# A change to a kernel

A Trainium2 kernel in raw Bass. Each change is traced through the code before it is run; then its result is given, and at the end why.

## The inputs

From the reference program:

~~~python
D_MODEL = 1024
BATCH = 1
SEQ = 256
DEPTH = 1
CHUNK = 64
GMLP_BLOCK = 128
GMLP_GROUPS = 4
GMLP_WIDTH = D_MODEL
GMLP_GROUP_DIM = GMLP_WIDTH // GMLP_GROUPS
SB_HEADS = 16
SB_HEAD_DIM = 64
SB_WIDTH = SB_HEADS * SB_HEAD_DIM
SB_QBLOCK = 128
D_FF = 2816
N_BRANCHES = 2
D_IN = 2 * GMLP_WIDTH + 3 * SB_WIDTH + N_BRANCHES * D_MODEL
EPS = 1e-6
DEPTH_2 = 2
N_HEADS = 16
HEAD_DIM = D_MODEL // N_HEADS
D_FF_2 = 4 * D_MODEL
N_A_LAYERS = DEPTH_2 // 2
N_B_LAYERS = DEPTH_2 - N_A_LAYERS
MOBA_BLOCK = 256
MOBA_TOPK = 3
MOBA_Q_CHUNK = 16
FOX_Q_BLOCK = 128
RMS_EPS = 1e-6
NEG_INF = -1e30
_drawn_inputs = setup_inputs
def setup_inputs(seed=0):
    out = dict(first_inputs(seed))
    for name, value in second_inputs(seed + 1).items():
        if name != "x":
            out[name + "_2"] = value
    return out
def setup_inputs(seed=0):
    import zlib
    import numpy as np
    out = dict(_drawn_inputs(seed))
    spreads = {}
    factors = {'b_gate': 5.164,
     'gmlp_ln_g': 4.17,
     'gmlp_ln_b': 3.738,
     'ff2_norm': 2.975,
     'attn_norm_2': 8.0,
     'kv_norm_2': 8.0,
     'mlp_norm_2': 3.553,
     'final_norm_2': 2.854}
    for name, (base, spread) in spreads.items():
        noise = np.random.default_rng([zlib.crc32(name.encode()), seed]).standard_normal(out[name].shape)
        drawn = base * np.exp(spread * noise) if base else spread * noise
        out[name] = __import__('jax').numpy.asarray(drawn.astype(out[name].dtype))
    for name, factor in factors.items():
        out[name] = (out[name] * factor).astype(out[name].dtype)
    return out
~~~

## The kernel

This version passes the check below. Parts that the changes do not touch are left out, as marked.

~~~python
from contextlib import ExitStack
import numpy as np
import concourse.bass as bass
from concourse import mybir
from concourse.alu_op_type import AluOpType as ALU
ACT = mybir.ActivationFunctionType
F32 = mybir.dt.float32
F32R = mybir.dt.float32r
BF16 = mybir.dt.bfloat16
I32 = mybir.dt.int32
AX_X = mybir.AxisListType.X
ds = bass.ds
P = 128
D = 1024
KT = D // P
TOK = 2
S = TOK * P
HEADS = 16
DH = 64
PAIRS = HEADS // 2
FF = 2816
FFC = 256
MLPC = 512
N_FF = FF // FFC
N_MLP = 4 * D // MLPC
GROUPS = 4
GD = D // GROUPS
CHUNK = 64
EPS = 1e-6
# ... lines 30 to 36 stand in the diff
OUT_ORDER = ((0, 0), (0, 1), (0, 2), (1, 0), (0, 3), (1, 1), (1, 2), (1, 3))
PROJ_SEMS = lambda chunks: {"pj_done": 2 * chunks}
TR = lambda sets: {"tr_ready": 4, "tr_hi": 8 * sets, "tr_lo": 8 * sets}
STAT = {"ms_done": 2, "rms_done": 2, "rstd_done": 2}
ROOT = {"ms_done": 2, "rms_done": 1, "rstd_done": 1}
def ff_sems(n):
    return {"up_done": 3 * n, "g_done": 4 * n, "nrm_done": 2 * n, "act_done": n, "h_done": n, "ht_hi": n, "ht_lo": n,
            "diag_done": 1, "rbc_ready": 1, "rbc_done": 1, "x_done": 4, "units": RING * n}
def mlp_sems(n):
    return {"up_done": 3 * n, "g_done": 4 * n, "h_done": 2 * n, "ht_hi": 2 * n, "ht_lo": 2 * n, "x_done": 4,
            "units": RING * n}
def att_sems(extra):
    return {"diag_done": 1, "rbc_ready": 1, "rbc_done": 1, "vall_done": 4, "v_done": PAIRS, "qt_done": PAIRS,
            "kt_done": PAIRS, "z_ready": HEADS, "r_ready": HEADS, "w_done": HEADS, "y_ready": PAIRS,
            "y_hi": PAIRS, "y_lo": PAIRS, "units": RING + 2 * PAIRS, **extra}
STICK = {"abs_done": HEADS, "exp_done": HEADS, "ln_done": HEADS, "sp_done": HEADS, "spm_done": HEADS,
         "wm_done": HEADS}
SOFT = {"bias_done": HEADS, "sm_done": HEADS, "p_done": HEADS, "rs_done": HEADS, "pn_done": HEADS}
PHASES = [
    ("turn_ff1", TR(1)), ("stat_ff1", STAT), ("ff1", ff_sems(N_FF)),
    ("turn_mix", TR(1)), ("stat_mix", ROOT), ("stick", att_sems(STICK)),
    ("a_in", {**PROJ_SEMS(4), "units": 16}), ("gates", {**PROJ_SEMS(4), "units": 16}),
    ("branch_b", {**PROJ_SEMS(2), "units": 8}), ("turn_a", TR(1)), ("branch_a", {**PROJ_SEMS(2), "units": 8}),
    ("turn_m", TR(1)), ("w_out", {"units": 8, "x_done": 4}),
    ("turn_ff2", TR(1)), ("stat_ff2", STAT), ("ff2", ff_sems(N_FF)),
# ... lines 62 to 82 left out
def unit_shapes():
    shapes = []
    for name, adds in PHASES:
        n = adds.get("units", 0)
        if name in ("ff1", "ff2"):
            shapes += [(1024, 2)] * 4
            for c in range(N_FF):
                shapes += ([(1024, 2)] * 4 if c < N_FF - 1 else []) + [(512, 1)] * 4
        elif name in ("stick", "moba", "fox"):
            shapes += [(1024, 1)] * (RING + 2 * PAIRS)
# ... lines 93 to 97 left out
def landed_value(c, i):
    def upto(u):
        return sum(16 * UNIT[v][1] for v in range(u % RAW, u + 1, RAW))
    if isinstance(i, int) and i == 0:
        return upto(c)
    return upto(c) + (upto(c + RING) - upto(c)) * i
def two_blocks(nc, x_in, ff1_norm, ff1_w_gate, ff1_w_up, ff1_w_down, mix_norm, w_in, b_gate, gmlp_ln_g,
               gmlp_ln_b, gmlp_w_s, gmlp_b_s, w_branch_a, w_branch_b, w_out, ff2_norm, ff2_w_gate, ff2_w_up,
               ff2_w_down, final_norm, attn_norm_2, moba_w_qkv_2, fox_w_q_2, w_o_2, kv_norm_2, w_kv_2, w_f_2,
               b_f_2, mlp_norm_2, w_up_2, w_down_2, final_norm_2, out):
    ctx = ExitStack()
    with ctx:
        def sb(name, shape, dt=F32, scope=ctx):
            return scope.enter_context(nc.sbuf_tensor(name, shape, dt))
        def sem(name):
            return ctx.enter_context(nc.semaphore(name))
        raw = sb("raw", [P, RAW, WIDE])
        w_hi = sb("w_hi", [P, RING, WIDE], F32R)
        w_lo = sb("w_lo", [P, RING, WIDE], F32R)
        x = sb("x", [P, TOK, D])
        side = sb("side", [P, TOK, D])
# ... lines 119 to 124 left out
        work = [sb(f"work{n}", [P, 2, 512]) for n in range(3)]
# ... lines 126 to 129 left out
        row_gain = sb("row_gain", [P, D])
# ... lines 131 to 137 left out
        diag = work[1][:, :, 0:P]
# ... lines 139 to 145 left out
        rstd_sq = sb("rstd_sq", [P, 2])
        ms_half = sb("ms_half", [P, 2])
        mx = sb("mx", [P, 2, 2])
        rsum = sb("rsum", [P, 2, 2])
        rinv = sb("rinv", [P, 2, 2])
# ... lines 151 to 157 stand in the diff
        ln_rstd = sb("ln_rstd", [P, TOK * GROUPS], scope=one)
        one.close()
        two = ctx.enter_context(ExitStack())
        xq_hi = sb("xq_hi", [P, KT, S], F32R, scope=two)
        xq_lo = sb("xq_lo", [P, KT, S], F32R, scope=two)
        dist = sb("dist", [P, 3 * P], scope=two)
        nslope = sb("nslope", [P, HEADS], scope=two)
        bias = sb("bias", [P, 2, 2, 3 * P], scope=two)
        dist_i = bias[:, 0, 0, :].bitcast(I32)
        wf = sb("wf", [P, KT, HEADS], scope=two)
        wf_hi = sb("wf_hi", [P, KT, HEADS], F32R, scope=two)
        wf_lo = sb("wf_lo", [P, KT, HEADS], F32R, scope=two)
        bf = sb("bf", [HEADS, 1], scope=two)
# ... lines 171 to 178 stand in the diff
        q_bank, k_bank, rbc_bank = bank[0], bank[1], bank[4]
        def y_bank(phase, pr):
            return bank[4] if phase == "stick" and pr == PAIRS - 1 else bank[3]
        landed = [sem(f"landed{n}") for n in range(RAW)]
        s = {name: sem(name) for name in (
            "hi_ready", "lo_ready", "used",
            "x_in", "rows_in", "gain_in", "gain_ready", "gain_cols", "gain_prod", "gain_in2", "blk1_in", "ws_ready", "wst_done",
            "ws_in", "pool_turns", "sp_turns", "const_done", "const2_done", "gate_in", "wf_in", "row2_in", "zero_done",
            "ms_done", "rms_done", "rstd_done", "rprod_done", "half_done", "diag_done", "rbc_ready", "rbc_done", "vall_done", "tr_ready", "tr_hi", "tr_lo",
            "up_done", "g_done", "nrm_done", "act_done", "h_done", "ht_hi", "ht_lo", "x_done", "rsq_done",
            "qt_done", "kt_done", "v_done", "z_ready", "r_ready",
            "abs_done", "exp_done", "ln_done", "sp_done", "spm_done", "w_done", "wm_done",
            "y_ready", "y_hi", "y_lo", "bias_done", "sm_done", "p_done", "rs_done", "pn_done",
            "pj_done", "gelu_done", "gate_done", "bn_done", "bna_done", "lns_done", "lnr_done", "ln_done2",
# ... lines 193 to 198 stand in the diff
        qkv_moba = [tiles(moba_w_qkv_2[0])[:, :, n * D:(n + 1) * D] for n in range(3)]
        kv = tiles(w_kv_2)
        qkv_fox = [tiles(fox_w_q_2[0]), kv[:, :, 0:D], kv[:, :, D:2 * D]]
        qkv_stick = [win[:, :, (2 + n) * D:(3 + n) * D] for n in range(3)]
        wo = [tiles(w_o_2[n]) for n in range(2)]
# ... lines 204 to 211 left out
        def consumed(eng, c, i=0):
            eng.wait_ge(s["used"], RING + c + 1 + RING * i)
        block = ctx.enter_context(nc.Block())
        @block.sync
        def _(sp):
            def room(c, i):
                sp.wait_ge(s["lo_ready"], RING + c - RAW + 1 + RING * i)
            def send(c, i, dst, src):
                sp.dma_start(dst, src).then_inc(landed[c % RAW], 16)
            def slot(c, k, w):
                return raw[:, c % RAW, 0:w].rearrange("p (k n) -> p k n", k=k)
            def small_loads():
                rows = [mix_norm[0:1], ff2_norm[0:1], attn_norm_2[0:1], attn_norm_2[1:2],
                        mlp_norm_2[0:1], mlp_norm_2[1:2], kv_norm_2.rearrange("(a n) -> a n", a=1)]
                for n, g in enumerate(rows):
                    sp.dma_start(gain_rows[8 * n + 8:8 * n + 16, :], g.rearrange("a (k p) -> (a k) p", p=P))\
                        .then_inc(s["rows_in"], 16)
                sp.dma_start(gain_rows[64:68, :], gmlp_b_s[0]).then_inc(s["rows_in"], 16)
                sp.dma_start(gain_rows[68:76, :], final_norm.rearrange("(k p) -> k p", p=P))\
                    .then_inc(s["rows_in"], 16)
                sp.dma_start(ws, gmlp_w_s[0].rearrange("g t s -> t g s")).then_inc(s["ws_in"], 16)
            def ff_units(phase, w_gate, w_up, w_down, after_first=None):
                b = at(phase, "units")
                wg, wu, wd = tiles(w_gate[0]), tiles(w_up[0]), tiles(w_down[0])
                def gate_up(c, i, chunk):
                    for j in range(4):
                        room(c + j, i)
                        for half, w in enumerate((wg, wu)):
                            send(c + j, i, slot(c + j, 2, 1024)[:, :, half * FFC:(half + 1) * FFC],
                                 w[:, 2 * j:2 * j + 2, ds(chunk * FFC, FFC)])
                def down(c, i, chunk):
                    for j in range(4):
                        room(c + j, i)
                        send(c + j, i, slot(c + j, 1, 512),
                             wd[:, ds(2 * chunk + j % 2, 1), (j // 2) * 512:(j // 2) * 512 + 512])
                gate_up(b, 0, 0)
                if after_first:
                    after_first()
                for i in range(0, N_FF - 1):
                    gate_up(b + 4, i, i + 1)
                    down(b + 8, i, i)
                down(b + RING * N_FF - 4, 0, N_FF - 1)
            def mlp_units(phase, w_up, w_down):
                b = at(phase, "units")
                wu, wd = tiles(w_up), tiles(w_down)
                def up(c, i, chunk):
                    for j in range(4):
                        room(c + j, i)
                        send(c + j, i, slot(c + j, 2, 1024), wu[:, 2 * j:2 * j + 2, ds(chunk * MLPC, MLPC)])
                def down(c, i, chunk):
                    for j in range(4):
                        room(c + j, i)
                        send(c + j, i, slot(c + j, 2, 1024),
                             wd[:, ds(4 * chunk + 2 * (j % 2), 2), (j // 2) * 512:(j // 2) * 512 + 512])
                up(b, 0, 0)
                for i in range(0, N_MLP - 1):
# ... lines 268 to 273 stand in the diff
                    for n, w in enumerate((q_w, k_w)):
                        room(u + n, 0)
                        send(u + n, 0, slot(u + n, 8, 1024), w[:, :, ds(pr * P, P)])
                def values(first, e):
                    for j in range(4):
                        u = first + j
                        room(u, 0)
                        send(u, 0, slot(u, 2, 1024), v_w[:, 2 * j:2 * j + 2, e * 512:(e + 1) * 512])
                values(b, 0)
                pair(b + 4, 0)
# ... lines 284 to 289 stand in the diff
                    for e in range(2):
                        for j in range(4):
                            c = b + 4 * e + j
                            room(c, i)
                            if n > 1 and e == 0 and j == 0:
                                sp.sem_inc(s["sp_turns"], 1)
                            send(c, i, slot(c, 2, 1024), w[:, 2 * j:2 * j + 2, ds(first + 512 * e, 512)])
                if n == 1:
                    body(0, 0)
# ... lines 299 to 304 stand in the diff
                    room(c, 0)
                    send(c, 0, slot(c, 2, 1024), w[:, 2 * j:2 * j + 2, e * 512:(e + 1) * 512])
            sp.dma_start(x[:, 0, :], x_in[0, 0:P, :]).then_inc(s["x_in"], 16)
            ff_units("ff1", ff1_w_gate, ff1_w_up, ff1_w_down, small_loads)
            att_units("stick", *qkv_stick)
            proj_units("a_in", win, lambda i: D - D * i)
            proj_units("gates", win, lambda i: 5 * D + D * i)
# ... lines 312 to 321 left out
            for tok in range(TOK):
                sp.wait_ge(s["second_out"], tok + 1)
                sp.dma_start(out[0, tok * P:(tok + 1) * P, 512:D], side[:, tok, 512:D]).then_inc(s["stored"], 16)
            sp.wait_ge(s["stored"], 32 * TOK)
        @block.gpsimd
        def _(pool):
# ... lines 328 to 335 left out
                                     pattern=[[-1, P]], channel_multiplier=1))
            const(pool.memset(ones[:], 1.0))
            const(pool.memset(nones[:], -1.0))
            const(pool.affine_select(out=tri[:], in_=ones[:], compare_op=ALU.is_ge, fill=0.0, base=0,
# ... lines 340 to 366 stand in the diff
                    pool.wait_ge(s["sm_done"], at(phase, "sm_done") + 2 * pr - 2)
                for h in range(2):
                    n, v = 2 * pr + h, bias[:, pr % 2, h, :]
                    if phase == "moba":
                        pool.tensor_scalar(v, dist[:], nslope[:, n:n + 1], None, ALU.mult)\
                            .then_inc(s["bias_done"], 1)
# ... lines 373 to 381 stand in the diff
                            u = v[:, t * P:(2 * t + 1) * P]
                            ins = pool.affine_select(out=u, in_=u, compare_op=ALU.is_ge, fill=NEG, base=t * P,
# ... lines 384 to 389 stand in the diff
                if old:
                    pool.wait_ge(s["y_ready"], own + pr - 1)
                    pool.sem_inc(s["pool_turns"], 1)
                else:
                    pool.wait_ge(s["y_ready"], own)
                    pool.wait_ge(s["vall_done"], at(phase, "vall_done") + 4)
                pool.tensor_copy(vn[:, e, :, :], side[:, :, ds(pr * P, P)]).then_inc(s["v_done"], 1)
                if phase != "stick":
                    return
                for h in range(2):
                    pool.wait_ge(s["sp_done"], 2 * pr + h + 1)
                    pool.sem_inc(s["pool_turns"], 1)
                    causal(work[1], h).then_inc(s["spm_done"], 1)
                if pr:
                    weights(pr - 1)
            def weights(pr):
                for h in range(2):
                    pool.wait_ge(s["w_done"], 2 * pr + h + 1)
                    pool.sem_inc(s["pool_turns"], 1)
                    causal(work[2], h).then_inc(s["wm_done"], 1)
            def pairs(phase):
                if phase == "fox":
                    pool.wait_ge(s["cn_done"], 1)
                if phase != "stick":
# ... lines 414 to 417 left out
                for i in range(1, PAIRS // 2):
                    for e in range(2):
                        if phase != "stick":
                            biases(phase, 2 * i + e)
# ... lines 422 to 446 stand in the diff
                const(pool.iota(dist_i[:, t:t + P + base], pattern=[[-1, P + base]], base=base,
                                channel_multiplier=1), "const2_done")
            const(pool.tensor_copy(dist[:], dist_i[:]), "const2_done")
            for t, base in ((0, 0), (P, P)):
# ... lines 451 to 453 left out
            for h in range(HEADS):
                const(pool.memset(nslope[:, h:h + 1], -float(np.float32(2.0 ** (-8.0 * (h + 1) / HEADS)))),
# ... lines 456 to 458 left out
            normalized("ff2", N_FF)
            pool.wait_ge(s["x_done"], at("stat_moba", "x_done"))
            pool.dma_start(row_gain[:], final_norm_2.rearrange("(a n) -> a n", a=1).broadcast_to([P, D]))\
# ... lines 462 to 469 left out
        @block.scalar
        def _(act):
            act.dma_start(gain_rows[0:8, :], ff1_norm.rearrange("a (k p) -> (a k) p", p=P))\
                .then_inc(s["gain_in"], 16)
            act.dma_start(x[:, 1, :], x_in[0, P:2 * P, :]).then_inc(s["x_in"], 16)
            act.preload_act_table_set("sqrt_and_others")
            def hi(c, i=0):
                if c >= UNITS:
                    return
                w = UNIT[c][0]
                act.wait_ge(landed[c % RAW], landed_value(c, i))
                act.wait_ge(s["used"], c + 1 + RING * i)
                act.activation(w_hi[:, c % RING, 0:w], raw[:, c % RAW, 0:w], ACT.Copy).then_inc(s["hi_ready"], 1)
            def stat(phase, ready=None):
                if ready is None:
                    act.preload_act_table_set("sqrt_and_others")
                for tok in range(TOK):
# ... lines 487 to 490 left out
                    act.activation(work[2][:].rearrange("p a b -> p (a b)"), x[:, tok, :], ACT.Square,
# ... lines 492 to 495 left out
            def inverse_root(phase, dst=rstd):
                act.wait_ge(s["x_done"], at(phase, "x_done"))
                for tok in range(TOK):
                    act.activation(work[2][:].rearrange("p a b -> p (a b)"), x[:, tok, :], ACT.Square,
# ... lines 500 to 503 left out
                act.activation(dst[:], rms[:], ACT.Exp, scale=-0.5).then_inc(s["rstd_done"], 1)
            def turned(phase, half, sets):
                banks = turn_banks(phase, half)
                for b in range(2):
                    act.wait_ge(s["tr_ready"], at(phase, "tr_ready") + 2 * half + b + 1)
                    for k in range(4 * half + 2 * b, 4 * half + 2 * b + 2):
                        for dst, g in sets:
                            src = banks[b][:, (k % 2) * S:(k % 2 + 1) * S]
                            scale = 1.0 if g is None else gain[:, 8 * g + k:8 * g + k + 1]
                            act.activation(dst[:, k, :], src, ACT.Copy, scale=scale).then_inc(s["tr_hi"], 1)
            def ffn(phase, n, stats):
                b, gated = at(phase, "units"), phase in ("ff1", "ff2")
                parts = 1 if gated else 2
                def chunk(c, m, before=lambda: None):
# ... lines 518 to 522 left out
                    if gated:
# ... lines 524 to 527 left out
                        act.activation(work[2][:, 0, :], work[1][:, 0, :], ACT.Silu).then_inc(s["act_done"], 1)
# ... lines 529 to 531 left out
                    if m > 1:
                        consumed(act, c + 3 - RING)
                    for t in range(parts):
                        act.wait_ge(s["h_done"], at(phase, "h_done") + parts * m + t + 1)
                        src = work[2][:, 1, :] if gated else work[1][:, t, :]
# ... lines 537 to 543 left out
            def attention(phase, soft, turn_b, stats):
# ... lines 545 to 574 left out
                def second_part(pr, e):
                    if pr:
                        act.wait_ge(s["y_ready"], at(phase, "y_ready") + pr)
                    for h in range(2):
                        act.wait_ge(s["r_ready"], hp + 2 * pr + h + 1)
# ... lines 580 to 582 left out
                def y_part(pr):
                    act.wait_ge(s["y_ready"], at(phase, "y_ready") + pr + 1)
                    act.activation(yt_hi[:, ds(pr, 1), :], y_bank(phase, pr)[:, 0:S], ACT.Copy).then_inc(s["y_hi"], 1)
# ... lines 586 to 609 left out
                if phase == "fox":
# ... lines 611 to 614 left out
                    act.activation(fe, fz, ACT.Abs, bias=bf[:]).then_inc(s["fabs_done"], 1)
                    act.wait_ge(s["fabs_done"], 1)
                    act.activation(fe, fe, ACT.Exp, scale=-1.0).then_inc(s["fexp_done"], 1)
                    act.wait_ge(s["fexp_done"], 1)
                    act.activation(fe, fe, ACT.Ln, bias=1.0).then_inc(s["fln_done"], 1)
# ... lines 620 to 683 left out
            def sigmoid(m, e, c, i):
                for tok in range(TOK):
                    act.wait_ge(s["pj_done"], at("gates", "pj_done") + 2 * m + tok + 1)
# ... lines 687 to 703 left out
            ffn("ff1", N_FF, lambda: stat("stat_ff1", lambda: act.wait_ge(s["x_in"], 32)))
# ... lines 705 to 729 left out
            ffn("ff2", N_FF, lambda: stat("stat_ff2"))
# ... lines 731 to 749 left out
            first, second = slice(0, 512), slice(512, D)
            for tok in range(TOK):
                act.wait_ge(s["x_done"], at("mlp1", "x_done") + tok + 1)
                act.activation(work[2][:, tok, :], x[:, tok, first], ACT.Square, scale=1.0 / 32.0,
# ... lines 754 to 758 left out
            for tok in range(TOK):
                act.wait_ge(s["x_done"], at("mlp1", "x_done") + 2 + tok + 1)
                act.activation(work[2][:, tok, :], x[:, tok, second], ACT.Square, scale=1.0 / 32.0,
# ... lines 762 to 767 left out
                act.activation(side[:, tok, first], x[:, tok, first], ACT.Copy, scale=rstd_f[:, tok:tok + 1])\
                    .then_inc(s["first_out"], 1)
                act.wait_ge(s["first_out"], tok + 1)
                act.dma_start(out[0, tok * P:(tok + 1) * P, first], side[:, tok, first]).then_inc(s["stored"], 16)
        @block.vector
        def _(dve):
            def lo(c, i=0):
                if c >= UNITS:
                    return
                w = UNIT[c][0]
                dve.wait_ge(s["hi_ready"], c + 1 + RING * i)
                dve.tensor_tensor(w_lo[:, c % RING, 0:w], raw[:, c % RAW, 0:w],
                                  w_hi[:, c % RING, 0:w].bitcast(F32), ALU.subtract).then_inc(s["lo_ready"], 1)
            def root(phase, dst=rstd):
                for tok in range(TOK):
                    dve.wait_ge(s["rms_done"], at(phase, "rms_done") + tok + 1)
                    dve.reciprocal(dst[:, tok:tok + 1], rms[:, tok:tok + 1]).then_inc(s["rstd_done"], 1)
            def scaled(tok):
                dve.scalar_tensor_tensor(x[:, tok, :], x[:, tok, :], rstd_f[:, tok:tok + 1], row_gain[:],
                                         ALU.mult, ALU.mult).then_inc(s["x_done"], 1)
# ... lines 788 to 793 left out
            def turned(phase, half, sets):
                banks = turn_banks(phase, half)
                for b in range(2):
                    dve.wait_ge(s["tr_hi"], at(phase, "tr_hi") + len(sets) * (4 * half + 2 * b + 2))
                    for k in range(4 * half + 2 * b, 4 * half + 2 * b + 2):
                        for low, high, g in sets:
# ... lines 800 to 803 left out
                            else:
                                dve.scalar_tensor_tensor(low[:, k, :], src, gain[:, 8 * g + k:8 * g + k + 1],
                                                         high[:, k, :].bitcast(F32), ALU.mult, ALU.subtract)\
                                    .then_inc(s["tr_lo"], 1)
            def ffn(phase, n, stats, ahead=lambda: None):
                b, gated = at(phase, "units"), phase in ("ff1", "ff2")
                def chunk(c, m, before=lambda: None):
# ... lines 811 to 814 left out
                    for q in range(4):
# ... lines 816 to 819 left out
                        dve.tensor_reduce(work[0][:, q // 2, (q % 2) * S:(q % 2 + 1) * S],
                                          up_banks(m)[q][:].rearrange("p (a b) -> p b a", a=2), AX_X, ALU.add)\
                            .then_inc(s["g_done"], 1)
                        if gated and m == n - 1 and q % 2:
                            dve.wait_ge(s["g_done"], at(phase, "g_done") + 4 * m + q + 1)
                            dve.tensor_tensor(work[1][:, q // 2, :].rearrange("p (a b) -> p a b", a=2),
                                              work[0][:, q // 2, :].rearrange("p (a b) -> p a b", a=2),
                                              rbc[:].unsqueeze(1).broadcast_to([P, 2, S]), ALU.mult)\
                                .then_inc(s["nrm_done"], 1)
                    lo(c + 7)
                    if gated:
                        dve.wait_ge(s["act_done"], at(phase, "act_done") + m + 1)
                        dve.wait_ge(s["nrm_done"], at(phase, "nrm_done") + 2 * m + 2)
                        dve.tensor_tensor(work[2][:, 1, :], work[2][:, 0, :], work[1][:, 1, :], ALU.mult)\
                            .then_inc(s["h_done"], 1)
                    else:
                        for t in range(2):
                            dve.wait_ge(s["g_done"], at(phase, "g_done") + 4 * m + 2 * t + 2)
                            dve.scalar_tensor_tensor(work[1][:, t, :], work[0][:, t, :], 0.0, work[0][:, t, :],
                                                     ALU.max, ALU.mult).then_inc(s["h_done"], 1)
# ... lines 840 to 859 left out
            def squared_root(phase):
                root(phase)
                dve.wait_ge(s["rstd_done"], at(phase, "rstd_done") + 2)
                dve.tensor_tensor(rstd_sq[:], rstd[:], rstd[:], ALU.mult).then_inc(s["rsq_done"], 1)
            def add_half(phase, scale, half, last_unit):
                consumed(dve, last_unit)
                first = 2 * half if phase in ("ff1", "ff2", "mlp0", "mlp1") else 4 * half
# ... lines 867 to 876 left out
            def attention(phase, kind, turn_b, stats):
# ... lines 878 to 880 left out
                def q_evac(c, e, src=q_bank):
                    consumed(dve, c)
                    dve.scalar_tensor_tensor(qt[:, e, :], src[:, 0:S], float(DH) ** -0.5, rbc[:],
                                             ALU.mult, ALU.mult).then_inc(s["qt_done"], 1)
                def k_evac(c, e, src=k_bank):
                    consumed(dve, c + 1)
                    dve.tensor_tensor(kt[:, e, :], src[:, 0:S], rbc[:], ALU.mult).then_inc(s["kt_done"], 1)
# ... lines 888 to 898 left out
                def second_part(pr):
                    e = pr % 2
                    for h in range(2):
                        if kind == "stick":
                            dve.wait_ge(s["ln_done"], own + 2 * pr + h + 1)
                            dve.scalar_tensor_tensor(work[1][:, h, 0:3 * P], bank[4 + 2 * e + h][:, 0:3 * P], 0.0,
                                                     work[0][:, h, 0:3 * P], ALU.max, ALU.add)\
                                .then_inc(s["sp_done"], 1)
# ... lines 907 to 914 left out
                def y_part(pr):
                    dve.wait_ge(s["y_hi"], at(phase, "y_hi") + pr + 1)
                    dve.tensor_tensor(yt_lo[:, ds(pr, 1), :], y_bank(phase, pr)[:, 0:S],
                                      yt_hi[:, ds(pr, 1), :].bitcast(F32), ALU.subtract).then_inc(s["y_lo"], 1)
# ... lines 919 to 941 left out
                if kind == "fox":
                    dve.wait_ge(s["rbc_done"], at(phase, "rbc_done") + 1)
                    dve.wait_ge(s["f_ready"], 1)
                    dve.tensor_tensor(fz, bank[5][0:HEADS, 0:S], rbc[0:HEADS, :], ALU.mult).then_inc(s["fz_done"], 1)
                    dve.wait_ge(s["fz_done"], 1)
                    dve.tensor_scalar(fm, fz, bf[:], 0.0, ALU.add, ALU.min).then_inc(s["fm_done"], 1)
                    dve.wait_ge(s["fm_done"], 1)
                    dve.wait_ge(s["fln_done"], 1)
                    dve.tensor_tensor(logft, fm, fe, ALU.subtract).then_inc(s["logft_done"], 1)
# ... lines 951 to 953 left out
                    dve.tensor_copy(flat(logf[:]), bank[5][:, S:S + TOK * HEADS]).then_inc(s["logf_done"], 1)
                    lo(b + 8)
                    dve.wait_ge(s["c_ready"], 1)
                    dve.tensor_copy(ct[:], bank[5][0:HEADS, 0:S]).then_inc(s["ct_done"], 1)
# ... lines 958 to 1012 left out
            def gate_bias(m, e, c, i):
                for tok in range(TOK):
                    consumed(dve, c, i)
                    g = gates[:, tok, ds(m * 512, 512)]
                    dve.scalar_tensor_tensor(g, bank[2 * e + tok][:], rstd[:, tok:tok + 1], g,
                                             ALU.mult, ALU.add).then_inc(s["pj_done"], 1)
            def gated(phase, half):
                def evac(m, e, c, i):
                    for tok in range(TOK):
# ... lines 1022 to 1024 left out
                        if half:
                            dve.tensor_tensor(v, bank[2 * e + tok][:], g, ALU.mult).then_inc(s["pj_done"], 1)
                        else:
                            t = work[1][:, tok, :]
                            dve.tensor_tensor(t, bank[2 * e + tok][:], g, ALU.mult).then_inc(s["pj_done"], 1)
                            dve.wait_ge(s["pj_done"], at(phase, "pj_done") + 2 * m + tok + 1)
                            dve.tensor_tensor(v, v, t, ALU.add).then_inc(s["m_done"], 1)
# ... lines 1032 to 1044 left out
            dve.sem_inc(s["lo_ready"], RING)
# ... lines 1046 to 1056 left out
            def small_copies():
# ... lines 1058 to 1065 left out
                dve.tensor_tensor(gain[:, 80:88], gain[:, 68:76], gain[:, 24:32], ALU.mult).then_inc(s["gain_prod"], 1)
# ... lines 1067 to 1071 left out
            for n in range(TOK * GROUPS):
                tok, g = divmod(n, GROUPS)
                dve.wait_ge(s["pj_done"], at("a_in", "pj_done") + 4)
# ... lines 1075 to 1086 left out
            dve.wait_ge(s["gate_in"], 64)
            chunks("gates", gate_bias)
            for n in range(TOK * GROUPS):
# ... lines 1090 to 1093 left out
                dve.scalar_tensor_tensor(u, bank[4 + 2 * tok + g // 2][:, (g % 2) * GD:(g % 2 + 1) * GD],
                                         gain[:, 64 + g:65 + g], u, ALU.add, ALU.mult).then_inc(s["ya_done"], 1)
# ... lines 1096 to 1136 left out
            def two_roots():
                dve.wait_ge(s["gain_in2"], 16)
# ... lines 1139 to 1142 left out
                dve.tensor_tensor(rstd[:], rstd[:], rstd_f[:], ALU.mult).then_inc(s["rprod_done"], 1)
            dve.wait_ge(s["const2_done"], 5 + HEADS)
# ... lines 1145 to 1158 left out
            first, second = slice(0, 512), slice(512, D)
# ... lines 1160 to 1183 left out
        def _(pe):
            def ready(c, i=0):
                pe.wait_ge(s["lo_ready"], RING + c + 1 + RING * i)
# ... lines 1187 to 1190 left out
            def slot(c, k, w):
                return [buf[:, c % RING, 0:w].rearrange("p (k n) -> p k n", k=k) for buf in (w_hi, w_lo)]
# ... lines 1193 to 1225 left out
            def token_rows(phase):
                pe.wait_ge(s["diag_done"], at(phase, "diag_done") + 1)
                dst = bank[7] if phase in ("ff1", "ff2") else rbc_bank
# ... lines 1229 to 1231 left out
            def ffn(phase, turn_phase, n, start, end, third=lambda: None, opening=lambda: None):
# ... lines 1233 to 1276 left out
                def last_down(c, m):
                    def unit(j, toks):
                        half = j // 2
                        w = slot(c + j, 2, 1024)
                        for tok in toks:
                            for k in range(2):
                                row = (j % 2) * 2 + k
# ... lines 1284 to 1297 left out
                def down(c, m, last):
                    for j in range(4):
# ... lines 1300 to 1306 left out
                        for k in range(n_k):
                            row = (j % 2) * n_k + k
# ... lines 1309 to 1327 left out
            def attention(phase, kind, turn_phase, turn_b, fill):
# ... lines 1329 to 1335 left out
                def project(c, n, half, banks=(q_bank, k_bank)):
                    if half == 0:
                        ready(c + n)
                    dst, src = banks[n], (xq, xkv)[n]
# ... lines 1340 to 1349 left out
                def scores(pr, e):
# ... lines 1351 to 1353 left out
                    for h in range(2):
                        rows = slice(h * DH, (h + 1) * DH)
# ... lines 1356 to 1369 left out
                def middle(pr, e):
                    if kind != "stick" and pr:
                        pe.wait_ge(s["w_done"], hp + 2 * pr)
                    for h in range(2):
                        if kind == "stick":
                            pe.wait_ge(s["spm_done"], at(phase, "spm_done") + 2 * pr + h + 1)
                            z, sp = z_bank(e, h), work[1]
# ... lines 1377 to 1387 left out
                        ins.then_inc(s["r_ready"], 1)
                def weighted(pr, e):
# ... lines 1390 to 1397 left out
                    for h in range(2):
                        rows = slice(h * DH, (h + 1) * DH)
                        pe.matmul(y[rows, 0:S], vn[:, e, 0, rows], work[2][:, h, 0:S],
                                  start=True, stop=False)
                    for h in range(2):
                        rows = slice(h * DH, (h + 1) * DH)
# ... lines 1404 to 1484 left out
            def chunk(phase, c, i, m, e, src, first_wait=None, hooks={}, bank_wait=False):
                if bank_wait:
                    pe.wait_ge(s["pj_done"], at(phase, "pj_done") + 2 * m - 2)
                first = 4 * e if phase == "w_out" else 2 * e
                rows_times(c, i, bank[first:first + 2], src, first_wait=first_wait, hooks=hooks)
# ... lines 1490 to 1510 left out
            pe.sem_inc(s["used"], RING)
# ... lines 1512 to 1541 left out
            for i in range(1, 2):
                for e in range(2):
                    chunk("a_in", b + 4 * e, i, 2 * i + e, e, XT, bank_wait=True)
            b = at("gates", "units")
            for i in range(0, 2):
                for e in range(2):
                    chunk("gates", b + 4 * e, i, 2 * i + e, e, XT, bank_wait=True)
            pe.wait_ge(s["y_lo"], PAIRS)
            for n in range(TOK * GROUPS):
                tok, g = divmod(n, GROUPS)
                pe.wait_ge(s["v_ln"], tok + 1)
# ... lines 1553 to 1601 left out
~~~

## The check

Each version is built for the chip and then run in the instruction-level simulator with its race detector on. The run must end, and the outputs must be finite and agree with the reference within bounds. A version can fail by a data race, a semaphore race, a deadlock, NaN or inf, wrong values, a read of memory that it has not written, or a refusal by the build. The simulator fills memory that was never written with NaN and refuses most reads of bytes that still belong to an earlier tile.

## Change 1, to the kernel above

~~~diff
--- before.py
+++ after.py
@@ -30,7 +30,7 @@
 NEG = -1e30
 FAR = 1e33
 RING = 8
-RAW = 4
+RAW = 6
 WIDE = 1024
 AHEAD = 4
 WARM = 10
@@ -151,7 +151,6 @@
         one = ExitStack()
         a_uv = sb("a_uv", [P, TOK, 2 * D], scope=one)
         gates = sb("gates", [P, TOK, 2 * D], scope=one)
-        ln_rows = sb("ln_rows", [P, 2, D], scope=one)
         wst = sb("wst", [P, GROUPS, P], scope=one)
         bn6 = sb("bn6", [P, TOK * GROUPS, 6], scope=one)
         bn2 = sb("bn2", [P, TOK * GROUPS, 2], scope=one)
@@ -171,8 +170,8 @@
         logf = sb("logf", [P, TOK, HEADS], scope=two)
         cn = sb("cn", [P, TOK, HEADS], scope=two)
         ct = sb("ct", [HEADS, S], scope=two)
-        c_all = sb("c_all", [P, HEADS, S], scope=two)
-        fz, fm, fe, logft = (c_all[0:HEADS, HEADS - 1 - n, :] for n in range(4))
+        c_all = sb("c_all", [P, 4, S], scope=two)
+        fz, fm, fe, logft = (c_all[0:HEADS, n, :] for n in range(4))
         c_dram = nc.dram_tensor("c_dram", [HEADS, S], F32, kind="Internal").ap()
         bank = [ctx.enter_context(nc.psum_tensor(f"bank{n}", [P, 512], F32)) for n in range(8)]
         up_bank, t_bank = bank[4:8], bank[6:8]
@@ -193,6 +192,7 @@
             "lng_done", "v_ln", "smix_ready", "ya_done", "prod_done", "m_done",
             "wf_hi_done", "wf_lo_done", "f_ready", "fz_done", "fabs_done", "fexp_done", "fln_done", "fm_done", "logft_done", "lt_ready", "logf_done",
             "c_ready", "ct_done", "cn_done", "ct_out", "c_in0", "c_in1", "shift_done", "tail_ready", "xg_done", "first_out", "second_out", "stored")}
+        ln_rows = [v[:].rearrange("p a b -> p (a b)") for v in work[0:2]]
         def tiles(w):
             return w.rearrange("(k p) n -> p k n", p=P)
         win, wba, wbb, wout = (tiles(w[0]) for w in (w_in, w_branch_a, w_branch_b, w_out))
@@ -268,6 +268,19 @@
                     up(b + 4, i, i + 1)
                     down(b + 8, i, i)
                 down(b + RING * N_MLP - 4, 0, N_MLP - 1)
+            def side_load(n):
+                if 2 <= n < 6:
+                    tok, half = divmod(n - 2, 2)
+                    sp.dma_start(gates[:, tok, half * D:(half + 1) * D],
+                                 b_gate[:, half * D:(half + 1) * D].broadcast_to([P, D])).then_inc(s["gate_in"], 16)
+                if n == 6:
+                    sp.dma_start(row_gain[:], final_norm.rearrange("(a n) -> a n", a=1).broadcast_to([P, D]))\
+                        .then_inc(s["gain_in2"], 16)
+            def norm_rows():
+                sp.wait_ge(s["sp_done"], HEADS)
+                sp.wait_ge(s["r_ready"], HEADS)
+                for row, dst in zip((gmlp_ln_g, gmlp_ln_b), ln_rows):
+                    sp.dma_start(dst, row.rearrange("a g c -> a (g c)").broadcast_to([P, D])).then_inc(s["blk1_in"], 16)
             def att_units(phase, q_w, k_w, v_w):
                 b = at(phase, "units")
                 def pair(u, pr):
@@ -284,6 +297,8 @@
                 values(b + 6, 1)
                 for pr in range(1, PAIRS):
                     pair(b + RING + 2 * pr, pr)
+                    if phase == "stick":
+                        side_load(pr)
             def proj_units(phase, w, col):
                 b, n = at(phase, "units"), dict(PHASES)[phase]["units"] // RING
                 def body(i, first):
@@ -299,6 +314,8 @@
                 else:
                     for i in range(0, n):
                         body(i, col(i))
+                        if phase == "a_in" and i == 0:
+                            norm_rows()
             def out_units(phase, w):
                 for n, (e, j) in enumerate(OUT_ORDER):
                     c = at(phase, "units") + n
@@ -340,27 +357,14 @@
                                      pattern=[[1, P]], channel_multiplier=-1))
             const(pool.affine_select(out=ntri[:], in_=nones[:], compare_op=ALU.is_ge, fill=0.0, base=0,
                                      pattern=[[-1, P]], channel_multiplier=1))
-            def side_load(m):
-                if m == 2:
-                    pool.dma_start(ln_rows[:, 0, :], gmlp_ln_g.rearrange("a g c -> a (g c)").broadcast_to([P, D]))\
-                        .then_inc(s["blk1_in"], 16)
-                if m == 3:
-                    pool.dma_start(ln_rows[:, 1, :], gmlp_ln_b.rearrange("a g c -> a (g c)").broadcast_to([P, D]))\
-                        .then_inc(s["blk1_in"], 16)
-                if 4 <= m < 8:
-                    tok, half = divmod(m - 4, 2)
-                    pool.dma_start(gates[:, tok, half * D:(half + 1) * D],
-                                   b_gate[:, half * D:(half + 1) * D].broadcast_to([P, D])).then_inc(s["gate_in"], 16)
-                if m == 8:
-                    pool.dma_start(row_gain[:], final_norm.rearrange("(a n) -> a n", a=1).broadcast_to([P, D]))\
-                        .then_inc(s["gain_in2"], 16)
             def causal(buf, h):
                 v = buf[:, h, 0:512].rearrange("p (b t) -> p b t", b=2)[:, :, 0:P]
                 return pool.affine_select(out=v, in_=v, compare_op=ALU.is_gt, fill=0.0, base=0,
                                           pattern=[[0, 2], [1, P]], channel_multiplier=-1)
             def gate_row(pr):
                 rows = c_dram[2 * pr:2 * pr + 2, :].rearrange("(a h) t -> a h t", a=1)
-                pool.dma_start(c_all[:, 2 * pr:2 * pr + 2, :], rows.broadcast_to([P, 2, S]))\
+                e = pr % 2
+                pool.dma_start(c_all[:, 2 * e:2 * e + 2, :], rows.broadcast_to([P, 2, S]))\
                     .then_inc(s[f"c_in{pr % 2}"], 16)
             def biases(phase, pr):
                 if pr >= 2:
@@ -373,9 +377,9 @@
                     else:
                         if h == 0:
                             pool.wait_ge(s[f"c_in{pr % 2}"], 16 * (pr // 2 + 1))
-                        pool.tensor_tensor(v[:, 0:P], cn[:, 0, n:n + 1].broadcast_to([P, P]), c_all[:, n, 0:P],
+                        pool.tensor_tensor(v[:, 0:P], cn[:, 0, n:n + 1].broadcast_to([P, P]), c_all[:, n % 4, 0:P],
                                            ALU.subtract)
-                        pool.tensor_tensor(v[:, P:3 * P], cn[:, 1, n:n + 1].broadcast_to([P, S]), c_all[:, n, :],
+                        pool.tensor_tensor(v[:, P:3 * P], cn[:, 1, n:n + 1].broadcast_to([P, S]), c_all[:, n % 4, :],
                                            ALU.subtract).then_inc(s["shift_done"], 1)
                         pool.wait_ge(s["shift_done"], n + 1)
                         for t in range(TOK):
@@ -384,6 +388,7 @@
                                                      pattern=[[-1, (t + 1) * P]], channel_multiplier=1)
                         ins.then_inc(s["bias_done"], 1)
                 if phase == "fox" and pr + 2 < PAIRS:
+                    pool.wait_ge(s["shift_done"], 2 * pr + 2)
                     gate_row(pr + 2)
             def pair(phase, pr, e, old):
                 own = at(phase, "y_ready")
@@ -422,25 +427,24 @@
                         pair(phase, 2 * i + e, e, True)
                 if phase == "stick":
                     weights(PAIRS - 1)
-            def normalized(phase, n, between=lambda m: None):
+            def normalized(phase, n):
                 pool.wait_ge(s["rbc_done"], at(phase, "rbc_done") + 1)
                 by_token = rbc[:].unsqueeze(1).broadcast_to([P, 2, S])
                 for m in range(n - 1):
-                    between(m)
                     for part in range(2):
                         pool.wait_ge(s["g_done"], at(phase, "g_done") + 4 * m + 2 * part + 2)
                         pool.tensor_tensor(work[1][:, part, :].rearrange("p (a b) -> p a b", a=2),
                                            work[0][:, part, :].rearrange("p (a b) -> p a b", a=2), by_token,
                                            ALU.mult).then_inc(s["nrm_done"], 1)
-            normalized("ff1", N_FF, side_load)
+            normalized("ff1", N_FF)
             pairs("stick")
             pool.wait_ge(s["blk1_in"], 32)
             for tok in range(TOK):
                 v = a_uv[:, tok, 0:D]
                 pool.wait_ge(s["ln_done2"], GROUPS * (tok + 1))
-                pool.tensor_tensor(v, v, ln_rows[:, 0, :], ALU.mult).then_inc(s["lng_done"], 1)
+                pool.tensor_tensor(v, v, ln_rows[0], ALU.mult).then_inc(s["lng_done"], 1)
                 pool.wait_ge(s["lng_done"], tok + 1)
-                pool.tensor_tensor(v, v, ln_rows[:, 1, :], ALU.add).then_inc(s["v_ln"], 1)
+                pool.tensor_tensor(v, v, ln_rows[1], ALU.add).then_inc(s["v_ln"], 1)
             pool.wait_ge(s["x_done"], at("turn_ff2", "x_done"))
             count["n"] = 0
             for t, base in ((0, 0), (P, P)):
~~~

### Trace

1. Hunks in order.
- `RAW` goes 4 → 6: `raw` slots, the `landed` semaphores, `room`, `slot`, `send`, `landed_value`, `hi` and `lo`.
- `ln_rows` (8 KiB) is removed from scope `one`. `c_all` shrinks from 16 to 4 rows, and `fz, fm, fe, logft` become rows 0..3.
- `ln_rows` becomes flat views of `work[0]` and `work[1]`.
- Sync gains `side_load` (`gates`, `row_gain`; `gate_in`, `gain_in2`) and `norm_rows` (`work[0:2]`; `blk1_in`), called in stick and after trip 0 of `a_in`.
- GpSimd loses its `side_load`. `gate_row` writes rows `2*e:2*e+2`, the bias reads use `n % 4`, and a `shift_done` wait is added. `normalized` loses `between`, and the norm multiplies read `ln_rows[0]` and `ln_rows[1]`.

2. Space. `raw` is `[P, RAW, WIDE]` fp32, so it grows by 2*1024*4 = 8192 bytes per partition. Scope `one` loses 2*1024*4 = 8192 bytes with `ln_rows`, a net of 0. Scope `two` loses 12*256*4 = 12288 bytes with `c_all`, a net of -4096. Neither peak grows. Two more semaphores are added. The Trainium skill (architecture page) gives 256 per core, and the printed name list is far below that. No build refusal shows here.

3. `RAW` on the send side. A unit is named by a pair (c, i), with true number c + RING*i and RING = 8. `room` waits for `lo_ready >= RING + c - RAW + 1 + RING * i`, which uses the true number. The destination is `raw[:, c % RAW, 0:w]` and the semaphore is `landed[c % RAW]`, both using c alone. Does c % RAW equal (c + 8i) % RAW? For RAW = 4 it does, since 8 is a multiple of 4. For RAW = 6 it does not for i = 1, since 8 % 6 = 2. Whether any sender passes a nonzero i has to be traced.

4. Senders of ff1, b = 0. `gate_up(b, 0, 0)` sends units 0..3 to slots 0,1,2,3. The loop then runs `gate_up(b + 4, i, i + 1)` and `down(b + 8, i, i)` for i = 0..9.
- i = 0: c = 4..7 go to slots 4,5,0,1 and c = 8..11 to slots 2,3,4,5. These are true numbers, so the slots are the intended ones.
- i = 1: c = 4..7 are true units 12..15 and go to slots 4,5,0,1. The true numbers would give 0,1,2,3. Then c = 8..11, units 16..19, go to slots 2,3,4,5 where 4,5,0,1 were due.
- i = 5 (middle): c = 4 is unit 44, slot 4 instead of 44 % 6 = 2.
- Last: `down(b + RING * N_FF - 4, 0, N_FF - 1)` passes true c = 84..87, slots 0..3.
So nonzero i is used from the second trip, and no sender line folds i into the slot.

5. What protects slot 4 at unit 12? Its previous writer is unit 10 (c = 10, i = 0), with `send(c + j, i, slot(c + j, 1, 512), ...)` writing floats 0..511 of slot 4. Unit 12 has c = 4, i = 1, and its `room` waits for `lo_ready >= 8 + 4 - 6 + 1 + 8` = 15. `dve.sem_inc(s["lo_ready"], RING)` starts the count at 8, so 15 means that 7 units, 0..6, have been subtracted. Unit 10 would need 8 + 11 = 19. Unit 12's first half writes `[:, :, 0:256]` of a two-row 1024 slot, which is floats 0..255 and 512..767 of slot 4. Floats 0..255 overlap unit 10's write.

6. Could something else order the two? Both DMAs are issued by Sync. The Trainium skill (DMA page) says that completion is not FIFO per issuing engine and that only the completion semaphore orders two DMAs. Sync waits on no `landed` semaphore in `room` or `send`. Unit 10 goes out after unit 4's `lo` (8 + 10 - 6 + 1 = 13), unit 11 after unit 5's, unit 12 after unit 6's. Each step in between depends on units 0..6 only. Nothing requires unit 10 to have landed before unit 12 writes, nor that ScalarE and VectorE have read it: `hi` reads `raw[:, c % RAW, 0:w]` of unit 10 only when `used >= 11`. Both the write against write and the write against the later reads of slot 4 are unordered.

7. Semaphore side. `landed_value(10, 0)` sums v = 4 and 10 in slot 4. From `unit_shapes`, units 4..7 have 2 DMAs and units 8..11 have 1, so the wait is `landed[4] >= 32 + 16 = 48`. Unit 12 also adds 32 to `landed[4]`, so its increments can meet that wait before unit 10's do. This is a semaphore fault on the same pair, downstream of the same overlapping issue.

8. Consumers in ff1. VectorE calls `lo(c + 7)` with default i, and the waits such as `consumed(act, c + 3 - RING)` carry no i, which suggests true numbers. The call lines of `hi` are left out. With true numbers, unit 12 is read from slot 0, where unit 14's bytes arrive, giving wrong weights. With folded numbers, the slot would match the sender, but step 5's overwrite would stand. The collision does not depend on the unseen lines.

9. `landed_value` for nonzero i also assumes that c and c + RING share a slot: `upto(c + RING) - upto(c)`. For c = 4, `upto(12)` walks v = 0, 6, 12 while `upto(4)` walks v = 4. The difference mixes two semaphores, a second consequence in any i-based consumer.

10. Fox row reuse. Pair pr writes rows 2e, 2e+1, and head n reads n % 4. Pair 3 gives heads 6,7 → rows 2,3, and e = 1 → rows 2,3: equal. The reload for pr + 2 waits for `shift_done >= 2 * pr + 2`. Each head's second subtract increments it. The first subtract carries no increment, and the Trainium skill (GPSIMD page) describes each core working through its own share in instruction order, so its reads precede that core's part of the second. The reload closes. The initial `gate_row` calls overwrite `fz`.. rows, but the values come through `c_dram` after `logft` is consumed. The waits around that issue are left out.

11. `norm_rows` writes `work[0]` and `work[1]` in full. `sp_done >= 16` covers VectorE's read of `work[0]` and `r_ready >= 16` covers PE's last read of `work[1]`. GpSimd waits `blk1_in >= 32`, matching 2 DMAs. The later `work[1]` use in the `t = work[1][:, tok, :]` branch cannot be fully ordered from printed lines. No verdict is drawn there.

12. `side_load` in stick: pr = 2..5 gives 4 DMAs, matching `gate_in >= 64`, and pr = 6 gives one, matching `gain_in2 >= 16`. The counts agree.

13. Weighing. The fault in steps 4 to 6 is met in the second trip of ff1, the first phase, long before the stick, fox or norm changes. It holds on every schedule, because no wait links unit 10's DMA to unit 12's. The data overlap on `raw` slot 4 comes with, and just ahead of, the ambiguous `landed[4]` wait. Wrong weights or a stalled count would follow only later. The forecast is a data race on `raw`, with a semaphore race as the nearest alternative.

Verdict before the run: it fails with a data race (chance of passing: 3 in 100).

### Result

The version failed with a data race.

~~~text
RaceCondition: Single-core race (core 0)
WRITE(raw) without proper synchronization with prior op WRITE(raw) that updates landed4 to 48, but this WRITE only waited on landed4 >= 32. Both are SDMA packets (numbered per (queue, engine) ring, over the whole run, in the order their producers registered them): prior is packets on HWDGE queue of SP (qSPDynamicHW) engines 0,1,2,3,4,5,6,7,8,9,10,11,12,13,14,15 (#29 on engine 0); current is packets on HWDGE queue of SP (qSPDynamicHW) engines 0,1,2,3,4,5,6,7,8,9,10,11,12,13,14,15 (#31 on engine 0): same ring (engine 0), but no packet from #29 up to (not including) #31 carries DMB or WB, and a b [cut]
Prior Instruction I-92 :  SP DMACopy wait:S[lo_ready]>=13 out=[dt.float32@raw_set+4096:[[6144, 128], [1, 512]]] in=[dt.float32@in_ff1_w_down_set+512:[[1024, 128], [1, 512]]] queue=qSPDynamicHW mode=Copy oob_is_err=True cce_op=AluOpType.bypass single_packet=False ant_dge_precooked=True  update:S[landed4]+=16
Current Instruction I-96 :  SP DMACopy wait:S[lo_ready]>=15 out=[dt.float32@raw_set+4096:[[6144, 128], [512, 2], [1, 256]]] in=[dt.float32@in_ff1_w_gate_set+512:[[2816, 128], [360448, 2], [1, 256]]] queue=qSPDynamicHW mode=Copy oob_is_err=True cce_op=AluOpType.bypass single_packet=False ant_dge_precooked=True  update:S[landed4]+=16
~~~

## Trying a fix

Steps 3 to 6 found it: I-92 is unit 10 (`lo_ready>=13`), I-96 is unit 12 named c = 4, i = 1 (`lo_ready>=15`); both write slot 4 at +4096. Unit 12 belongs in slot 0. The message is cut. Senders, `hi` and `lo` need true numbers, in MLP and projection loops too.

~~~diff
--- before.py
+++ after.py
@@ -249,6 +249,6 @@
                     after_first()
                 for i in range(0, N_FF - 1):
-                    gate_up(b + 4, i, i + 1)
-                    down(b + 8, i, i)
+                    gate_up(b + 4 + RING * i, 0, i + 1)
+                    down(b + 8 + RING * i, 0, i)
                 down(b + RING * N_FF - 4, 0, N_FF - 1)
             def mlp_units(phase, w_up, w_down):
@@ -266,6 +266,6 @@
                 up(b, 0, 0)
                 for i in range(0, N_MLP - 1):
-                    up(b + 4, i, i + 1)
-                    down(b + 8, i, i)
+                    up(b + 4 + RING * i, 0, i + 1)
+                    down(b + 8 + RING * i, 0, i)
                 down(b + RING * N_MLP - 4, 0, N_MLP - 1)
             def side_load(n):
@@ -305,6 +305,6 @@
                     for e in range(2):
                         for j in range(4):
-                            c = b + 4 * e + j
-                            room(c, i)
+                            c = b + 4 * e + j + RING * i
+                            room(c, 0)
                             if n > 1 and e == 0 and j == 0:
                                 sp.sem_inc(s["sp_turns"], 1)
@@ -479,4 +479,5 @@
             act.preload_act_table_set("sqrt_and_others")
             def hi(c, i=0):
+                c, i = c + RING * i, 0
                 if c >= UNITS:
                     return
@@ -777,4 +778,5 @@
         def _(dve):
             def lo(c, i=0):
+                c, i = c + RING * i, 0
                 if c >= UNITS:
                     return
~~~

Each unit now takes its slot, semaphore and landed count from its true number, so a slot's previous unit is exactly six back, the one whose subtraction `room` awaits. Unit 12 goes to slot 0 behind unit 6's. Space and wait counts stay. The remaining risk lies in what the first fault hid: `norm_rows` overwriting `work[0]` and `work[1]`, where left-out lines may still use them, and the reused `c_all` rows. A pass is the likelier outcome. Chance of passing: 72 in 100.

The patched version passed the check.

The run confirms that true numbering ends the race in the simulator; a chip was not tried. The patch cures the fault and gives up nothing of the change. "Space and wait counts stay" holds for `room`; for a call with nonzero i, `hi` can now wait on another `landed` semaphore and for another count. The calls of `hi` are left out, as are some of `lo`, so the printed lines do not show whether any passes a nonzero i and needs those two hunks. No run tested the MLP, projection, `hi` or `lo` hunks alone. The interpolation left in `landed_value` still assumes that RAW divides RING.

## Why change 1 failed

The deciding rule is on the Trainium skill's DMA page: even on one engine and queue, a later DMA's write is not held behind an earlier DMA's write, so the page orders them by a wait on the earlier one's completion semaphore, and here no wait rested on it. Before the change, 4 divided 8, so c and c + RING*i named the same slot, and `room` guarded the slot that was written. A chip could be harmed too: no wait holds unit 12's write back until unit 10's weights have landed and been read (inferred, not run).

The trace in hindsight. Steps 3 to 6 decided it and hold: the slot mismatch, the waits and the overlap match the message. Step 1 calls both norm instructions multiplies, but the second adds `ln_rows[1]`. Step 7's ambiguous wait is not in the patched version, where unit 12 increments `landed[0]`; step 9's mixed difference is gone for `hi` as well, since `hi` now folds i to 0. Step 8 left the numbering of `hi` open because its calls are left out. Step 10's remark on the initial `gate_row` calls rests on left-out lines, and step 11 left the later `work[1]` use open. The passing run supports both in the simulator only.

To carry over. When the size of a ring buffer changes, check that it still divides the stride used in (c, i) unit numbering; otherwise the slot and semaphore indices of senders and readers must use the same true number, `c + RING*i`, as the room wait.
